# A change to a kernel

A Trainium2 kernel in raw Bass. Each change is traced through the code before it is run; then its result is given, and at the end why.

## The inputs

From the reference program:

~~~python
D_MODEL = 1024
BATCH = 1
SEQ = 256
DEPTH = 1
GRID_W = 64
CTX_LEN = 256
MIX_W = D_MODEL
F_GROUPS = 4
F_DIM = D_MODEL // 8
FOURIER_W = F_GROUPS * F_DIM
GDN_HEADS = 4
GDN_DK = D_MODEL // 8
GDN_DV = D_MODEL // 8
QK_W = GDN_HEADS * GDN_DK
V_W = GDN_HEADS * GDN_DV
IN_W = FOURIER_W + 2 * QK_W + 2 * V_W + 4 * GDN_HEADS
SHORT_CONV = 3
CHUNK = 64
D_FF = ((8 * D_MODEL // 3 + 127) // 128) * 128
EPS = 1e-6
DEPTH_2 = 2
Q_BLOCK = 128
ROPE_BASE = 10000.0
RET_HEADS = 4
RET_DK = 128
RET_DV = 256
RET_QK = RET_HEADS * RET_DK
RET_V = RET_HEADS * RET_DV
LRU_WIDTH = D_MODEL
LRU_BLOCKS = 8
LRU_BW = LRU_WIDTH // LRU_BLOCKS
CONV_W = 4
LRU_C = 8.0
FOX_HEADS = 8
FOX_DH = 128
FOX_W = FOX_HEADS * FOX_DH
D_FF_2 = 4 * D_MODEL
N_BRANCH = 3
SPLITS = (RET_QK, RET_QK, RET_V, RET_V, LRU_WIDTH, LRU_WIDTH, FOX_W, FOX_W, FOX_W, FOX_HEADS, N_BRANCH * D_MODEL)
D_IN = 2 * RET_QK + 2 * RET_V + 2 * LRU_WIDTH + 3 * FOX_W + FOX_HEADS + N_BRANCH * D_MODEL
def setup_inputs(seed=0):
    out = dict(first_inputs(seed))
    for name, value in second_inputs(seed + 1).items():
        if name != "x":
            out[name + "_2"] = value
    return out
def setup_inputs(seed=0):
    import zlib
    import numpy as np
    out = dict(_drawn_inputs(seed))
    spreads = {}
    factors = {'c_ctx': 3.913, 'conv_b_2': 3.066, 'lru_b_a_2': 38.095, 'lru_b_x_2': 8.0, 'ctx': 2.678}
    for name, (base, spread) in spreads.items():
        noise = np.random.default_rng([zlib.crc32(name.encode()), seed]).standard_normal(out[name].shape)
        drawn = base * np.exp(spread * noise) if base else spread * noise
        out[name] = jnp.asarray(drawn.astype(out[name].dtype))
    for name, factor in factors.items():
        out[name] = (out[name] * factor).astype(out[name].dtype)
    return out
~~~

## The kernel

This version passes the check below. Parts that the changes do not touch are left out, as marked.

~~~python
import math
from contextlib import ExitStack
import numpy as np
import concourse.bass as bass
from concourse import mybir
P = 128
D = 1024
KT = D // P
T = 256
TT = T // P
EPS = 1e-6
CH = 2048
RAW = 4
D_FF = 2816
FB = D_FF // P
GRID_W = 64
ROWS = T // GRID_W
# ... lines 18 to 20 left out
N_Q, N_KV, N_UZ = 0, 2, 6
N_OUT1, N_UP, N_DOWN = 10, 14, 36
N_LAYER = 47
(L_FQK, L_FV, L_G2, L_RQK, L_RV, L_LX, L_FOXO, L_LY, L_LRU, L_RG, L_G1, L_G0, L_RETO, L_LRUO, L_WOUT, L_MLP) = (
    0, 8, 12, 16, 20, 24, 28, 32, 36, 37, 41, 45, 49, 53, 57, 61)
LAYER_CH = 93
# ... lines 27 to 36 left out
    first = at
# ... lines 38 to 47 left out
A_TRIL, A_STR, A_LVL, A_CC, A_SC, A_CL, A_SL = 0, 128, 384, 384 + 14 * 128, 384 + 15 * 128, 384 + 16 * 128, 384 + 16 * 128 + 512
# ... lines 49 to 54 left out
def build_program(nc, io, layers=LAYERS):
# ... lines 56 to 61 left out
    with ctx:
# ... lines 63 to 70 left out
        def new(name, shape, dt=f32):
            n = 4
            for s in shape[1:]:
                n *= s
            return at(name, shape, room((n + 31) // 32 * 32), dt)
        raw = new("raw", [P, RAW, CH])
        w_hi = new("w_hi", [P, 2, CH], f32r)
        w_lo = new("w_lo", [P, 2, CH], f32r)
        x = new("x", [P, KT, T])
        room(192)
        F = [room(8192) for _ in range(4)]
        room(64)
        act_hi = [at(f"act_hi{i}", [P, KT, T], F[i], f32r) for i in range(2)]
        act_lo = [at(f"act_lo{i}", [P, KT, T], F[2 + i], f32r) for i in range(2)]
# ... lines 85 to 89 left out
        vec = new("vectors", [P, NV])
        sw = new("small_weights", [P, N_SW])
# ... lines 92 to 97 stand in the diff
        mod = new("mod", [P, 48])
        mod_ctx = new("mod_ctx", [P, 16])
        gs = new("gain_scale", [P, 4, KT])
        eps = new("eps", [P, 1])
        std = new("std", [P, T])
        rstd = new("rstd", [P, T])
        sm = new("smalls", [P, 12, 32])
        room((64 - place[0]) % 256)
        A = [room(8192) for _ in range(7)]
# ... lines 107 to 109 left out
        ps = ctx.enter_context(nc.psum_tensor("ps", [P, 8, 512], f32))
        sems = {}
        def S(name):
            if name not in sems:
                sems[name] = ctx.enter_context(nc.semaphore(name))
            return sems[name]
# ... lines 116 to 121 left out
            def mark(self, ins):
                ins.then_inc(self.sem, 1)
                self.n = self.n + 1
# ... lines 125 to 130 left out
        def bmid(ap, n):
            ap = ap.unsqueeze(1)
            return ap.to_broadcast([ap.shape[0], n, ap.shape[2]])
        def flat(ap):
            s = ap.shape
            return ap if len(s) == 2 else ap.rearrange("p a b -> p (a b)") if len(s) == 3 else ap.rearrange("p a b c -> p (a b c)")
# ... lines 137 to 169 left out
        yfd = at("yfd", [P, 8, T], A[6])
        m1 = at("m1", [P, 4, 2, P], A[2])
        Z = at("Z", [P, 2, 4, 2, P], A[1])
        norm_sq1, norm_h1 = at("norm_sq1", [P, KT, T], A[4]), at("norm_h1", [P, KT, T], A[5])
        xc = at("xc", [P, KT, T], A[3])
# ... lines 175 to 178 left out
        y1 = at("y1", [P, KT, T], A[5])
        h_up = at("h_up", [P, KT, T], F[2])
# ... lines 181 to 188 left out
        y_down = at("y_down", [P, KT, T], F[0])
        sq_down = at("sq_down", [P, KT, T], F[2])
        s01 = at("s01", [P, 2 * KT, T], A[0])
        s0, s1 = s01[:, 0:KT, :], s01[:, KT:2 * KT, :]
        s2, s3, s4, s5, s6 = (at(f"s{i}", [P, KT, T], A[i]) for i in range(2, 7))
        s7, s8 = at("s7", [P, KT, T], R[0]), at("s8", [P, KT, T], R[1])
        a4, a5, a6 = s4, s5, s6
        vtok_f, vtok_r = at("vtok_f", [P, 2, D], A[2]), at("vtok_r", [P, 2, D], R[0])
        mlp_hi = at("mlp_hi", [P, 16, T], A[0], f32r)
        mlp_lo = at("mlp_lo", [P, 16, T], A[2], f32r)
        relu = at("relu", [P, 2, 512], A[6])
        rsq = at("rsq", [P, 2, 512], A[6] + 4096)
        fox_s = at("fox_s", [P, 8, 384], A[4])
# ... lines 202 to 216 stand in the diff
            sp.dma_start(cc[:, :], io["consts_common"]).then_inc(S("cc_loaded"), 16)
            sp.dma_start(x[:, :, :], io["xT"]).then_inc(S("x_loaded"), 16)
            sp.dma_start(xc[:, :, :], io["ctxT"]).then_inc(S("ctx_loaded"), 16)
            for m in range(ADA_FIRST):
                sp.dma_start(ada_first[m], io["ada"][m]).then_inc(S(f"ada_first{m}"), 16)
# ... lines 222 to 231 left out
            with sp.Fori(1, rounds) as i:
                for s in range(RAW):
                    sp.wait_ge(S("chunk_done"), i * RAW + (s - RAW + 1))
                    load(i * RAW + s, s)
# ... lines 236 to 242 stand in the diff
        def _(pool):
# ... lines 244 to 247 left out
                pool.dma_start(ada_raw[:, m % 2, :], io["ada"][m + ADA_FIRST]).then_inc(S(f"ada_loaded{m % 2}"), 16)
# ... lines 249 to 258 stand in the diff
                    return
                if strict:
                    pe.wait_ge(S("evicted"), j)
                elif not isinstance(j, int) or j >= 2:
                    pe.wait_ge(S("evicted"), j - 1)
            def feat_chunk(wp, bank, s, ready=None):
                if ready is not None:
                    pe.wait_ge(S("act_ready"), ready - 1)
                for b in range(2):
                    for k in range(KT):
                        if ready is not None and b == 0 and k == 4:
                            pe.wait_ge(S("act_ready"), ready)
                        o = (b * KT + k) * P
# ... lines 272 to 281 stand in the diff
                return last
            def tok_chunk(wp, bank, s):
# ... lines 284 to 289 left out
            def job(fn, n0, j0, count, s, strict=False):
# ... lines 291 to 294 left out
                if count >= 8:
# ... lines 296 to 302 left out
                    if count % 4:
# ... lines 304 to 325 stand in the diff
            def ada_mm(i, bank, free=None):
                if i > 0:
                    pe.wait_ge(S("ada_out"), i if free is None else free)
# ... lines 329 to 344 left out
            def small_mm(h, col):
                for k in range(KT):
                    strip = k % 4 * 32
                    last = mm(ps[strip:strip + 32, 7, col:col + T], sw_wide[:, k, :], h[:, k, :], start=k < 4, stop=k >= 4)
                return last
# ... lines 350 to 367 left out
                last = mm(ps[:, 5, 2 * c:2 * c + 2], mod_rows[:, c * P:(c + 1) * P], sel[:, 0:2], start=True, stop=True)
# ... lines 369 to 379 stand in the diff
                n = N_KV + c
                begin(n, n)
                bank = n % 2 * 2
                if c == 0:
                    pe.wait_ge(S("evicted"), 2)
# ... lines 385 to 536 left out
            for h in range(HEADS):
                for t in range(2):
# ... lines 539 to 558 stand in the diff
            up(FB // 4 * 4, FB % 4)
            pe.wait_ge(S("mid_ready"), FB - 3)
            for o in range(KT):
                for k in range(FB):
                    i = o * FB + k
                    n, b = N_DOWN + i // 16, i % 16
                    if b == 0:
# ... lines 566 to 587 stand in the diff
                        more = {"ready": ready} if c == 0 and ready is not None else {}
                        fn((n0 + off + c) % 2, (j0 + JL(off) + c) % 2, src, **more).then_inc(S("chunk_done"), 1)
                        if c < len(after) and after[c]:
                            after[c]()
# ... lines 592 to 598 stand in the diff
# ... lines 599 to 658 left out
                def ret_tr():
# ... lines 660 to 662 left out
                    for b in range(8):
                        for t in range(2):
# ... lines 665 to 680 stand in the diff
# ... lines 681 to 686 left out
                last.then_inc(S("chunk_done"), 1)
                pe.wait_ge(S("lru_ev"), 16 * L + 4)
# ... lines 689 to 723 stand in the diff
            def prep(n, s4, s2, o=0):
                if isinstance(n, int):
# ... lines 726 to 735 left out
            def evict(dst, bank, n_done, func=ACT.Copy, scale=1.0, src=None):
                act.wait_ge(S("chunk_done"), n_done + 1)
                act_(dst, ps[:, bank, :] if src is None else src, func, scale=scale).then_inc(S("evicted"), 1)
            def job(n0, j0, count, dst, func=ACT.Copy, scale=1.0, sl=slice(0, 512), hook=None):
# ... lines 740 to 751 left out
                if looped:
                    with act.Fori(0, looped // 4) as i:
# ... lines 754 to 774 stand in the diff
                    act_(hi[:, 4 * hf:4 * hf + 4, :], src[:, 4 * hf:4 * hf + 4, :], ACT.Copy).then_inc(S("split_hi"), 1)
# ... lines 776 to 788 left out
# ... lines 789 to 806 stand in the diff
                act.wait_ge(S("chunk_done"), n + 1)
# ... lines 808 to 868 left out
            act_(m1[:, :, :, :].rearrange("p (a g) m n -> p a (g m n)", a=2), ps[:, 4:6, :], ACT.Copy).then_inc(S("four_ev"), 1)
            act.wait_ge(S("four_mm"), 2)
            act_(Z[:, :, :, :, :].rearrange("p t (a g) m n -> p (t a) (g m n)", a=2), ps[:, 4:8, :], ACT.Copy)\
                .then_inc(S("four_ev"), 1)
# ... lines 873 to 888 stand in the diff
                if not (first and c < 2):
                    act.wait_ge(S("evicted"), i + (J_UP + c - 1))
# ... lines 891 to 912 left out
            for c in range(FB % 4):
                up_steps(FB // 4 * 4, c)
            up_silu(FB // 4 * 4, FB % 4)
# ... lines 916 to 935 stand in the diff
                    for c in range(4):
                        n = n0 + off + c
                        prep(n + 2, (n + 2) % RAW, n % 2)
                        evict(dst(c), (j0 + JL(off) + c) % 2, n)
                        if c < len(after) and after[c]:
                            after[c]()
                def to(t):
                    return lambda c: flat(t[:, 2 * c:2 * c + 2, :])
# ... lines 944 to 1034 left out
                group(L_G0, to(s4), [ret_gates, hi_of(sp_ + 3, s3, act_hi[0])])
                group(L_RETO, to(s3), [gelu, tanh_gate(s5, "g1_tanh", j0 + JL(L_G1) + 4), tanh_gate(s4, "g0_tanh", j0 + JL(L_RETO)),
# ... lines 1037 to 1049 stand in the diff
                        evict(relu[:, s, :], s, i + (n + c), ACT.Relu)
                        act.wait_ge(S("mlp_sq"), e + 1)
# ... lines 1052 to 1065 stand in the diff
            tt, ts, stt = nc.vector.tensor_tensor, nc.vector.tensor_scalar, nc.vector.scalar_tensor_tensor
            red = nc.vector.tensor_reduce
            def prep(n, s4, s2):
                if isinstance(n, int) and n >= total:
                    return
                dve.wait_ge(S("hi_ready"), n + 1)
                tt(w_lo[:, s2, :], raw[:, s4, :], w_hi[:, s2, :].bitcast(f32), ALU.subtract).then_inc(S("lo_ready"), 1)
            def job(n0, count, hook=None):
                def four(i, m):
                    for c in range(m):
                        n = n0 + c + 2
                        prep(i + n, n % RAW, n % 2)
                        if hook:
                            hook(i, c)
                looped = loop_part(n0, count)
                if looped:
                    with dve.Fori(0, looped // 4) as i:
                        four(i * 4, 4)
                for r in range(looped, count, 4):
                    four(r, min(4, count - r))
            def rs(k, src, dst):
                dve.wait_ge(S("norm_std"), k + 1)
                nc.vector.reciprocal(rstd[:, :], std[:, :]).then_inc(S("norm_rstd"), 1)
                dve.wait_ge(S("norm_rstd"), k + 1)
                marks = []
                for hf in range(2):
                    o = slice(4 * hf, 4 * hf + 4)
                    order.mark(tt(dst[:, o, :], src[:, o, :], bmid(rstd[:, :], 4), ALU.mult))
                    marks.append(order.n)
                return marks
            def split_lo(e, src, hi, lo):
                for hf in range(2):
# ... lines 1098 to 1126 stand in the diff
                order(nc.vector.reciprocal(t1, t1))
# ... lines 1128 to 1145 left out
            marks = [rs(0, x, norm_h1)]
# ... lines 1147 to 1151 left out
            tt(mod[:, 0:16], both[:, 0, :], V("b_ada", 16), ALU.add).then_inc(S("mods_done"), 1)
            dve.wait_ge(S("mods_done"), 1)
# ... lines 1154 to 1162 stand in the diff
                .then_inc(S("sw_wide"), 1)
# ... lines 1164 to 1346 left out
            order(nc.vector.reciprocal(sm[:, 5, 0:8], sm[:, 5, 0:8]))
# ... lines 1348 to 1372 stand in the diff
            UP_MARKS = 8
# ... lines 1374 to 1426 left out
            up_lo(FB, FB % 2)
# ... lines 1428 to 1440 stand in the diff
                tt(sm[:, 3, 0:8], sm[:, 6, 8:16], v("lam", 8), ALU.max).then_inc(S("lam_abs"), 1)
# ... lines 1442 to 1445 left out
                dve.wait_ge(S("ada_out"), 20 + 12 * L)
# ... lines 1447 to 1453 stand in the diff
# ... lines 1454 to 1457 left out
                def group(off, after=(), n0=n0):
                    for c in range(4):
                        n = n0 + off + c
                        prep(n + 2, (n + 2) % RAW, n % 2)
                        for f in (after[c] if c < len(after) else ()):
                            f()
# ... lines 1464 to 1612 left out
                group(L_G0, [[], [ret_y], [lo_of(sp_ + 3, s3, 0)], [gelu_a, gelu_b]])
# ... lines 1614 to 1626 stand in the diff
                        dve.wait_ge(S("evicted"), i + (j + c + 1))
                        tt(rsq[:, s, :], relu[:, s, :], relu[:, s, :], ALU.mult).then_inc(S("mlp_sq"), 1)
                        dve.wait_ge(S("mlp_hi"), e + 1)
                        b = bass.ds((i + c) * 2, 2)
# ... lines 1631 to 1650 stand in the diff
# ... lines 1651 to 1662 left out
        group, second = i // (2 * size), i % (2 * size) >= size
# ... lines 1664 to 1670 left out
    norm = 1.0 / math.sqrt(T * P)
# ... lines 1672 to 1676 left out
    half = P // 2
# ... lines 1678 to 1708 left out
    for L in range(LAYERS):
        g = lambda name: np.asarray(a[name])[L]
        w = g("w_in_2")
        cut = np.cumsum([0, 512, 512, 1024, 1024, 1024, 1024, 1024, 1024, 1024, 8, 3072])
# ... lines 1713 to 1719 left out
        for hf in range(2):
# ... lines 1721 to 1733 left out
    for L in range(LAYERS):
# ... lines 1735 to 1746 left out
    for L in range(LAYERS):
# ... lines 1748 to 1765 left out
~~~

## The check

Each version is built for the chip and then run in the instruction-level simulator with its race detector on. The run must end, and the outputs must be finite and agree with the reference within bounds. A version can fail by a data race, a semaphore race, a deadlock, NaN or inf, wrong values, a read of memory that it has not written, or a refusal by the build. The simulator fills memory that was never written with NaN and refuses most reads of bytes that still belong to an earlier tile.

## Change 1, to the kernel above

~~~diff
--- before.py
+++ after.py
@@ -92,6 +92,7 @@
         sw_wide = new("small_wide", [P, KT, 32])
         cs = new("silu_c", [P, 3, KT])
         cth = new("silu_c_tanh", [P, 3 * KT])
+        junk = new("junk", [P, 1])
         cs32 = new("silu_c_wide", [P, KT, 32])
         sel = new("strip_rows", [P, 32])
         mod_raw = new("mod_raw", [P, 3, 48])
@@ -202,15 +203,15 @@
         fox_pt = at("fox_pt", [P, 8, 384], A[0])
         MAT_BANK = (4, 1)
         J_OUT1, J_UP, J_DOWN = 10, 14, 36
-        J_LAYER = 44
+        J_LAYER = 40
         def JL(o):
             return o if o <= L_LRU else o - 1
-        LAYER_J = 92
+        LAYER_J = 80
         def loop_part(n0, count):
             k = count // 4 * 4 - (4 if n0 + count + 2 > total and count % 4 == 0 else 0)
             return k if k >= 8 else 0
         def source(e):
-            return e if e < 4 else 4 + (e - 4) // 7 * 6 + ((e - 4) % 7 - ((e - 4) % 7 > 1))
+            return 0 if e == 0 else 1 + (e - 1) // 5 * 4 + (e - 1) % 5 - 1
         @block.sync
         def _(sp):
             sp.dma_start(vec[:, :], io["vecs"]).then_inc(S("vec_loaded"), 16)
@@ -236,7 +237,7 @@
             for n in range(rounds * RAW, total):
                 sp.wait_ge(S("chunk_done"), n - RAW + 1)
                 load(n, n % RAW)
-            sp.wait_ge(S("x_new"), 2 * (2 + 2 * layers))
+            sp.wait_ge(S("x_new"), 4 * (2 + 2 * layers))
             sp.dma_start(io["out"], x[:, :, :]).then_inc(S("stored"), 16)
             sp.wait_ge(S("stored"), 16)
         @block.gpsimd
@@ -249,10 +250,10 @@
         @block.tensor
         def _(pe):
             mm, tr = nc.tensor.matmul, nc.tensor.transpose
-            def mm3(out, ah, al, bh, bl, first, last):
-                mm(out, ah, bh, start=first, stop=False)
-                mm(out, ah, bl, start=False, stop=False)
-                return mm(out, al, bh, start=False, stop=last)
+            def mm3(out, ah, al, bh, bl, first, last, shared=False):
+                mm(out, ah, bh, start=first, stop=False, skip_group_check=shared)
+                mm(out, ah, bl, start=False, stop=False, skip_group_check=shared)
+                return mm(out, al, bh, start=False, stop=last, skip_group_check=shared)
             def begin(n, j, strict=False):
                 pe.wait_ge(S("lo_ready"), n + 1)
                 if j is None:
@@ -272,10 +273,22 @@
                         last = mm3(ps[:, bank, b * T:(b + 1) * T], w_hi[:, wp, o:o + P], w_lo[:, wp, o:o + P],
                                    act_hi[s][:, k, :], act_lo[s][:, k, :], k == 0, k == KT - 1)
                 return last
-            def up_chunk(wp, slot, bank):
+            def mod_chunk(wp, bank, s, m):
                 for k in range(KT):
+                    pe.wait_ge(S("mod_lo"), 8 * m + k + 1)
+                    for b in range(2):
+                        o = (b * KT + k) * P
+                        last = mm3(ps[:, bank, b * T:(b + 1) * T], w_hi[:, wp, o:o + P], w_lo[:, wp, o:o + P],
+                                   act_hi[s][:, k, :], act_lo[s][:, k, :], k + b == 0, k == KT - 1, shared=True)
+                return last
+            def up_chunk(wp, slot, bank, m=None):
+                for k in range(KT):
+                    if m is not None:
+                        pe.wait_ge(S("up_h"), k + 1)
                     mm(ps[:, bank, 0:T], raw[:, slot, k * P:(k + 1) * P], h_up[:, k, :], start=k == 0, stop=k == KT - 1)
                 for k in range(KT):
+                    if m is not None:
+                        pe.wait_ge(S("mod_lo"), 8 * m + k + 1)
                     o = (KT + k) * P
                     last = mm3(ps[:, bank, T:2 * T], w_hi[:, wp, o:o + P], w_lo[:, wp, o:o + P],
                                act_hi[1][:, k, :], act_lo[1][:, k, :], k == 0, k == KT - 1)
@@ -304,22 +317,23 @@
                         four(count // 4 * 4, count % 4)
                 else:
                     four(0, count)
-            def deep_chunk(wp, bank, s, ready=None):
+            def deep_chunk(wp, c, hf, ready=None):
                 for k in range(16):
                     if ready is not None and k >= 10 and k % 2 == 0:
                         pe.wait_ge(S("mlp_ready"), ready - 7 + k // 2)
-                    last = mm3(ps[:, bank, 0:T], w_hi[:, wp, k * P:(k + 1) * P], w_lo[:, wp, k * P:(k + 1) * P],
-                               mlp_hi[:, k, :], mlp_lo[:, k, :], k == 0, k == 15)
+                    last = mm3(ps[:, 2 + c // 2, c % 2 * T:c % 2 * T + T], w_hi[:, wp, k * P:(k + 1) * P],
+                               w_lo[:, wp, k * P:(k + 1) * P], mlp_hi[:, k, :], mlp_lo[:, k, :],
+                               k == 0 and hf == 0 and c % 2 == 0, k == 15 and hf == 1, shared=True)
                 return last
-            def norm_half(k, sq, hf):
-                pe.wait_ge(S("norm_sq"), 2 * k + hf + 1)
-                for b in range(4 * hf, 4 * hf + 4):
+            def norm_part(k, sq, q):
+                pe.wait_ge(S("norm_sq"), 4 * k + q + 1)
+                for b in (2 * q, 2 * q + 1):
                     last = mm(ps[:, 7, 0:T], omean, sq[:, b, :], start=b == 0, stop=b == KT - 1)
-                if hf == 1:
+                if q == 3:
                     last.then_inc(S("norm_ms"), 1)
             def norm(k, sq):
-                norm_half(k, sq, 0)
-                norm_half(k, sq, 1)
+                for q in range(4):
+                    norm_part(k, sq, q)
             def keep_warm(n, bank=6):
                 for _ in range(n):
                     mm(ps[:, bank, :], ident, cc[:, :], start=True, stop=True)
@@ -369,11 +383,12 @@
             last.then_inc(S("mod_mm"), 1)
             ada(0, 4)
             ada(1, 6)
-            pe.wait_ge(S("act_ready"), 2)
-            job(feat_chunk, N_Q, 0, 2, 1)
+            begin(N_Q, 0)
+            mod_chunk(N_Q % 2, 0, 1, 0).then_inc(S("chunk_done"), 1)
+            job(feat_chunk, N_Q + 1, 1, 1, 1)
             ada(2, 4)
             pe.wait_ge(S("sw_wide"), 1)
-            pe.wait_ge(S("act_ready"), 4)
+            pe.wait_ge(S("mod_lo"), 16)
             small_mm(xc, 0)
             small_mm(norm_h1, T).then_inc(S("ab_rows_mm"), 1)
             for c in range(4):
@@ -539,20 +554,24 @@
                     last = tr(ps[:, 6 + h // 2, h % 2 * T + t * P:h % 2 * T + t * P + P], o_tok[:, t, h, :], ident)
             last.then_inc(S("o_tr"), 1)
             ada(29, 2)
-            pe.wait_ge(S("act_ready"), 6)
-            job(feat_chunk, N_OUT1, J_OUT1, 3, 1, strict=True)
-            norm_half(2, norm_sq1, 0)
-            job(feat_chunk, N_OUT1 + 3, J_OUT1 + 3, 1, 1)
-            norm_half(2, norm_sq1, 1)
+            pe.wait_ge(S("act_ready"), 2)
+            pe.wait_ge(S("evicted"), J_OUT1)
+            for c in range(4):
+                begin(N_OUT1 + c, None)
+                feat_chunk((N_OUT1 + c) % 2, c, 1).then_inc(S("chunk_done"), 1)
+                if c > 0:
+                    norm_part(2, norm_sq1, c - 1)
+            norm_part(2, norm_sq1, 3)
             ada(30, 4)
             norm(3, norm_sq1)
             ada(31, 5)
-            pe.wait_ge(S("act_ready"), 8)
             def up(i, m):
                 for c in range(m):
+                    first = isinstance(i, int) and i == 0
                     pe.wait_ge(S("lo_ready"), i + (N_UP + c + 1))
-                    pe.wait_ge(S("evicted"), i + (J_UP + c - 3) if not isinstance(i, int) or i > 0 else J_UP)
-                    up_chunk((N_UP + c) % 2, (N_UP + c) % RAW, c % 4).then_inc(S("chunk_done"), 1)
+                    pe.wait_ge(S("evicted"), J_UP if first else i + (J_UP + c - 3))
+                    more = {"m": 2} if first and c == 0 else {}
+                    up_chunk((N_UP + c) % 2, (N_UP + c) % RAW, c % 4, **more).then_inc(S("chunk_done"), 1)
             up(0, 4)
             with pe.Fori(1, FB // 4) as i:
                 up(i * 4, 4)
@@ -566,22 +585,23 @@
                         pe.wait_ge(S("lo_ready"), n + 1)
                     if o == 0 and k >= FB - 3:
                         pe.wait_ge(S("mid_ready"), k + 1)
-                    if k == 0:
-                        pe.wait_ge(S("evicted"), J_DOWN + (o - 1 if o >= 1 else 0))
-                    last = mm3(ps[:, o % 2, 0:T], w_hi[:, n % 2, b * P:(b + 1) * P], w_lo[:, n % 2, b * P:(b + 1) * P],
+                    if o == 0 and k == 0:
+                        pe.wait_ge(S("evicted"), J_DOWN)
+                    last = mm3(ps[:, 2 + o // 2, o % 2 * T:o % 2 * T + T], w_hi[:, n % 2, b * P:(b + 1) * P], w_lo[:, n % 2, b * P:(b + 1) * P],
                                mid_hi1[:, k, :], mid_lo1[:, k, :], k == 0, k == FB - 1)
-                    if b == 15:
+                    if o % 2 == 1 and k == FB - 1:
+                        last.then_inc(S("down_done"), 1)
+                    elif b == 15:
                         last.then_inc(S("chunk_done"), 1)
-                if o == 5:
-                    norm_half(4, sq_down, 0)
-            norm_half(4, sq_down, 1)
-            keep_warm(9)
+                if o % 2 == 0 and o >= 2:
+                    norm_part(4, sq_down, o // 2 - 1)
+            norm_part(4, sq_down, 3)
+            keep_warm(4)
             for L in range(layers):
                 n0, j0 = N_LAYER + L * LAYER_CH, J_LAYER + L * LAYER_J
-                ns, ar = 5 + 4 * L, 8 + 14 * L
-                keep_warm(6)
+                ns, ar = 5 + 4 * L, 2 + 10 * L
                 norm(ns, a6)
-                keep_warm(9)
+                keep_warm(4)
                 def group(fn, off, src, after=(), ready=None, n0=n0, j0=j0):
                     for c in range(4):
                         begin(n0 + off + c, j0 + JL(off) + c)
@@ -592,7 +612,8 @@
                 nlf = sm[:, 1, 0:16].rearrange("p (t h) -> p t h", t=2)
                 def ff_rows():
                     pe.wait_ge(S("sw_wide"), 2 + L)
-                    small_mm(a5, 0).then_inc(S("ff_rows_mm"), 1)
+                    pe.wait_ge(S("ff_h"), L + 1)
+                    small_mm(a6, 0).then_inc(S("ff_rows_mm"), 1)
                 def ff():
                     pe.wait_ge(S("ff_rows"), L + 1)
                     small_tr(rows, 2, 8).then_inc(S("ff_mm"), 1)
@@ -665,16 +686,18 @@
                             last = tr(ps[:, 4 + b // 2, b % 2 * T + t * P:b % 2 * T + t * P + P],
                                       o_[:, t, b // 2, b % 2 * P:b % 2 * P + P], ident)
                     last.then_inc(S("ret_tr"), 1)
-                group(feat_chunk, L_FQK, 1, ready=ar + 2)
+                begin(n0 + L_FQK, j0 + L_FQK)
+                mod_chunk((n0 + L_FQK) % 2, (j0 + L_FQK) % 2, 1, 3 + 2 * L).then_inc(S("chunk_done"), 1)
+                job(feat_chunk, n0 + L_FQK + 1, j0 + L_FQK + 1, 3, 1)
                 group(feat_chunk, L_FQK + 4, 1)
                 group(tok_chunk, L_FV, 1, [ff_rows, ff])
                 group(feat_chunk, L_G2, 1, [None, None, cum, lambda: fox_scores(0)])
                 group(feat_chunk, L_RQK, 1, [lambda: fox_scores(4)])
                 group(tok_chunk, L_RV, 1, [None, None, lambda: fox_tr(0), lambda: fox_tr(4)])
                 group(feat_chunk, L_LX, 1, [fox_out, rope])
-                group(feat_chunk, L_FOXO, 0, [None, ret_scores, ret_out], ready=ar + 4)
+                group(feat_chunk, L_FOXO, 0, [None, ret_scores, ret_out], ready=ar + 2)
                 group(feat_chunk, L_LY, 1)
-                pe.wait_ge(S("act_ready"), ar + 6)
+                pe.wait_ge(S("act_ready"), ar + 4)
                 n = n0 + L_LRU
                 begin(n, j0 + JL(L_LRU), strict=True)
                 pe.wait_ge(S("ret_o"), L + 1)
@@ -689,35 +712,37 @@
                 group(feat_chunk, L_RG, 1)
                 group(feat_chunk, L_G1, 1, [None, None, ret_tr])
                 group(feat_chunk, L_G0, 1)
-                group(feat_chunk, L_RETO, 0, ready=ar + 8)
-                group(feat_chunk, L_LRUO, 0, ready=ar + 10)
-                group(feat_chunk, L_WOUT, 1, [None, None, lambda: norm_half(ns + 1, a6, 0)], ready=ar + 12)
-                norm_half(ns + 1, a6, 1)
-                keep_warm(6)
+                group(feat_chunk, L_RETO, 0, ready=ar + 6)
+                group(feat_chunk, L_LRUO, 0, ready=ar + 8)
+                for c in range(4):
+                    n, j = n0 + L_WOUT + c, j0 + JL(L_WOUT) + c
+                    begin(n, j if c < 2 else None)
+                    feat_chunk(n % 2, c, 1, ready=ar + 10 if c == 0 else None).then_inc(S("chunk_done"), 1)
+                    if c > 0:
+                        norm_part(ns + 1, a6, c - 1)
+                norm_part(ns + 1, a6, 3)
+                keep_warm(4)
                 norm(ns + 2, a6)
-                keep_warm(9)
+                keep_warm(4)
                 for hf in range(2):
                     n = n0 + L_MLP + 16 * hf
-                    j = j0 + JL(L_MLP) + 16 * hf
+                    j = j0 + JL(L_MLP) + 8 * hf
                     if hf == 0:
                         begin(n, j)
-                        feat_chunk(n % 2, j % 2, 1, ready=ar + 14).then_inc(S("chunk_done"), 1)
+                        mod_chunk(n % 2, j % 2, 1, 4 + 2 * L).then_inc(S("chunk_done"), 1)
                         job(feat_chunk, n + 1, j + 1, 3, 1)
                         job(feat_chunk, n + 4, j + 4, 4, 1)
                     else:
                         job(feat_chunk, n, j, 8, 1)
                     all_ready = 8 * (2 * L + hf + 1)
                     pe.wait_ge(S("mlp_ready"), all_ready - 3)
-                    begin(n + 8, j + 8)
-                    deep_chunk((n + 8) % 2, (j + 8) % 2, 1, ready=all_ready).then_inc(S("chunk_done"), 1)
-                    job(deep_chunk, n + 9, j + 9, 3, 1)
-                    if hf == 0:
-                        job(deep_chunk, n + 12, j + 12, 4, 1)
-                    else:
-                        job(deep_chunk, n + 12, j + 12, 2, 1)
-                        norm_half(ns + 3, a6, 0)
-                        job(deep_chunk, n + 14, j + 14, 2, 1)
-                norm_half(ns + 3, a6, 1)
+                    for c in range(8):
+                        begin(n + 8 + c, None)
+                        deep_chunk((n + 8 + c) % 2, c, hf, ready=all_ready if c == 0 else None).then_inc(S("chunk_done"), 1)
+                        if hf == 1 and c % 2 == 0 and c >= 2:
+                            norm_part(ns + 3, a6, c // 2 - 1)
+                norm_part(ns + 3, a6, 3)
+                keep_warm(4)
         @block.scalar
         def _(act):
             act_ = nc.scalar.activation
@@ -754,21 +779,29 @@
                         four(i * 4, 4)
                 for r in range(looped, count, 4):
                     four(r, min(4, count - r))
-            def square(src, sq, hf, sem, n):
-                o = slice(4 * hf, 4 * hf + 4)
-                act.wait_ge(S(sem), n)
-                act_(sq[:, o, :], src[:, o, :], ACT.Square).then_inc(S("norm_sq"), 1)
-            def norm(k, src, sq, first=None, second=None):
-                if second is None:
-                    for hf in range(2):
-                        o = slice(4 * hf, 4 * hf + 4)
-                        act_(sq[:, o, :], src[:, o, :], ACT.Square).then_inc(S("norm_sq"), 1)
-                else:
-                    if first is not None:
-                        square(src, sq, 0, *first)
-                    square(src, sq, 1, *second)
+            def sqrt_table():
+                act_(junk[:, :], eps[:, :], ACT.Sqrt)
+            def square(src, sq, q, sem=None, n=None):
+                if sem is not None:
+                    act.wait_ge(S(sem), n)
+                act_(sq[:, 2 * q:2 * q + 2, :], src, ACT.Square).then_inc(S("norm_sq"), 1)
+            def root(k):
                 act.wait_ge(S("norm_ms"), k + 1)
                 act_(std[:, :], ps[:, 7, 0:T], ACT.Sqrt, bias=eps[:, :]).then_inc(S("norm_std"), 1)
+            def norm_x(k, src, sq, first=None):
+                for q in range(4):
+                    more = () if first is None else ("x_new", first + q)
+                    square(src[:, 2 * q:2 * q + 2, :], sq, q, *more)
+                root(k)
+            def two(ap):
+                return ap.rearrange("p (b t) -> p b t", b=2)
+            def mod_hi(m, src, sh, hi):
+                for b in range(KT):
+                    act.wait_ge(S("mod_pre"), 8 * m + b + 1)
+                    if sh is None:
+                        act_(hi[:, b, :], src[:, b, :], ACT.Copy).then_inc(S("mod_hi"), 1)
+                    else:
+                        act_(hi[:, b, :], src[:, b, :], ACT.Identity, bias=sh[:, b:b + 1]).then_inc(S("mod_hi"), 1)
             def split(e, src, hi):
                 for hf in range(2):
                     act.wait_ge(S("split_src"), 2 * source(e) + hf + 1)
@@ -789,18 +822,18 @@
             act_(cth[:, :], vec[:, 0:3 * KT], ACT.Tanh, scale=0.5).then_inc(S("c_tanh"), 1)
             act.wait_ge(S("eps_set"), 1)
             act.wait_ge(S("x_loaded"), 16)
-            norm(0, x, norm_sq1)
+            norm_x(0, x, norm_sq1)
             act.wait_ge(S("norm_rstd"), 1)
             act.wait_ge(S("ctx_loaded"), 16)
-            norm(1, xc, norm_sq1)
+            norm_x(1, xc, norm_sq1)
             act.wait_ge(S("mod_rows_mm"), 1)
             act_(mod_rows[:, :].rearrange("p (a b) -> p a b", a=4), ps[:, 1:5, :], ACT.Copy).then_inc(S("mod_rows_ev"), 1)
             prep(0, 0, 0)
             prep(1, 1, 1)
             ada(0, 4)
-            split(0, norm_h1, act_hi[1])
+            mod_hi(0, norm_h1, None, act_hi[1])
             ada(1, 6)
-            split(1, xc, act_hi[0])
+            mod_hi(1, xc, None, act_hi[0])
             for c in range(2):
                 n = N_Q + c
                 prep(n + 2, (n + 2) % RAW, n % 2)
@@ -873,16 +906,25 @@
             act.wait_ge(S("four_mm"), 3)
             act.wait_ge(S("o_ss"), 1)
             act_(yfd[:, 0:4, :].rearrange("p (a b) t -> p a (b t)", a=2), ps[:, 4:6, :], ACT.Copy).then_inc(S("split_src"), 1)
-            split(2, yfd, act_hi[1])
+            split(0, yfd, act_hi[1])
             ada(29, 2)
-            job(N_OUT1, J_OUT1, 2, lambda i: flat(y1[:, 2 * i:2 * i + 2, :]))
-            square(y1, norm_sq1, 0, "evicted", J_OUT1 + 2)
-            job(N_OUT1 + 2, J_OUT1 + 2, 2, lambda i: flat(y1[:, 2 * i + 4:2 * i + 6, :]))
-            norm(2, y1, norm_sq1, second=("evicted", J_OUT1 + 4))
+            for c in range(4):
+                n = N_OUT1 + c
+                if c < 3:
+                    prep(n + 2, (n + 2) % RAW, n % 2)
+                else:
+                    sqrt_table()
+                square(two(ps[:, c, :]), norm_sq1, c, "chunk_done", n + 1)
+            root(2)
+            prep(N_OUT1 + 5, (N_OUT1 + 5) % RAW, (N_OUT1 + 5) % 2)
             ada(30, 4)
-            norm(3, x, norm_sq1, ("x_new", 1), ("x_new", 2))
+            norm_x(3, x, norm_sq1, 1)
+            for b in range(KT):
+                act.wait_ge(S("mod_pre"), 16 + b + 1)
+                act_(h_up[:, b, :], norm_h1[:, b, :], ACT.Identity, bias=mod[:, 24 + b:25 + b]).then_inc(S("up_h"), 1)
+                act.wait_ge(S("up_h"), b + 1)
+                act_(act_hi[1][:, b, :], h_up[:, b, :], ACT.Copy).then_inc(S("mod_hi"), 1)
             ada(31, 5)
-            split(3, h_up, act_hi[1])
             def up_steps(i, c):
                 n, s, e, first = N_UP + c, c % 2, i + c, isinstance(i, int) and i == 0
                 act.wait_ge(S("chunk_done"), i + (n + 1))
@@ -916,20 +958,26 @@
             outs = 0
             for c in range(11):
                 n = N_DOWN + c
-                prep(n + 2, (n + 2) % RAW, n % 2)
-                while outs < KT and (outs * FB + FB - 1) // 16 == c:
-                    evict(y_down[:, outs, :], outs % 2, n, src=ps[:, outs % 2, 0:T])
+                if c < 9:
+                    prep(n + 2, (n + 2) % RAW, n % 2)
+                elif c == 9:
+                    sqrt_table()
+                while outs < 4 and (2 * outs * FB + 2 * FB - 1) // 16 == c:
+                    square(two(ps[:, 2 + outs, :]), sq_down, outs, "down_done", outs + 1)
                     outs += 1
-                    if outs == 4:
-                        square(y_down, sq_down, 0, "evicted", J_DOWN + 4)
-            norm(4, y_down, sq_down, second=("evicted", J_DOWN + 8))
+            root(4)
+            for n in (N_LAYER, N_LAYER + 1):
+                prep(n, n % RAW, n % 2)
             for L in range(layers):
                 n0, j0 = N_LAYER + L * LAYER_CH, J_LAYER + L * LAYER_J
-                ns, sp_ = 5 + 4 * L, 4 + 7 * L
+                ns, sp_ = 5 + 4 * L, 5 * L
                 if L == 0:
                     act.dma_start(cu[:, 0:N_CB], io["consts_b"]).then_inc(S("consts_b"), 16)
-                norm(ns, x, a6, ("x_new", 4 * L + 3), ("x_new", 4 * L + 4))
-                split(sp_, a5, act_hi[1])
+                norm_x(ns, x, a6, 5 + 8 * L)
+                mod_hi(3 + 2 * L, a5, mod[:, 0:8], act_hi[1])
+                for b in range(KT):
+                    ins = act_(a6[:, b, :], a5[:, b, :], ACT.Identity, bias=mod[:, b:b + 1])
+                ins.then_inc(S("ff_h"), 1)
                 act.wait_ge(S("lam_abs"), L + 1)
                 act_(sm[:, 3, 0:8], sm[:, 3, 0:8], ACT.Exp, scale=-1.0).then_inc(S("lam_exp"), 1)
                 def group(off, dst, after=(), n0=n0, j0=j0):
@@ -1037,13 +1085,20 @@
                                        hi_of(sp_ + 4, s2, act_hi[0])])
                 group(L_LRUO, to(s7))
                 split(sp_ + 5, s0, act_hi[1])
-                group(L_WOUT, to(s5), [None, lambda: square(a5, a6, 0, "evicted", j0 + JL(L_WOUT) + 2)])
-                norm(ns + 1, a5, a6, second=("evicted", j0 + JL(L_MLP)))
-                norm(ns + 2, x, a6, ("x_new", 4 * L + 5), ("x_new", 4 * L + 6))
-                split(sp_ + 6, a5, act_hi[1])
+                for c in range(4):
+                    n = n0 + L_WOUT + c
+                    if c < 3:
+                        prep(n + 2, (n + 2) % RAW, n % 2)
+                    else:
+                        sqrt_table()
+                    square(two(ps[:, c, :]), a6, c, "chunk_done", n + 1)
+                root(ns + 1)
+                prep(n0 + L_MLP + 1, (n0 + L_MLP + 1) % RAW, (n0 + L_MLP + 1) % 2)
+                norm_x(ns + 2, x, a6, 9 + 8 * L)
+                mod_hi(4 + 2 * L, a5, mod[:, 24:32], act_hi[1])
                 for hf in range(2):
                     n = n0 + L_MLP + 16 * hf
-                    j = j0 + JL(L_MLP) + 16 * hf
+                    j = j0 + JL(L_MLP) + 8 * hf
                     def mlp_steps(i, c, n=n, j=j, hf=hf):
                         s = (j + c) % 2
                         e = 8 * (2 * L + hf) + i + c
@@ -1052,14 +1107,18 @@
                         act_(mlp_hi[:, bass.ds((i + c) * 2, 2), :], rsq[:, s, :].rearrange("p (b t) -> p b t", b=2), ACT.Copy)\
                             .then_inc(S("mlp_hi"), 1)
                     job(n, j, 8, None, hook=mlp_steps)
-                    if hf == 0:
-                        job(n + 8, j + 8, 8, lambda i: a4[:, bass.ds(i, 1), :], sl=slice(0, T))
-                    else:
-                        job(n + 8, j + 8, 4, lambda i: a5[:, i:i + 1, :], sl=slice(0, T))
-                        job(n + 12, j + 12, 1, lambda i: a5[:, i + 4:i + 5, :], sl=slice(0, T))
-                        square(a5, a6, 0, "y_sum", 2 * L + 1)
-                        job(n + 13, j + 13, 3, lambda i: a5[:, i + 5:i + 6, :], sl=slice(0, T))
-                norm(ns + 3, a5, a6, second=("y_sum", 2 * L + 2))
+                    for c in range(8):
+                        m = n + 8 + c
+                        last = hf == 1 and c >= 6
+                        if not last:
+                            prep(m + 2, (m + 2) % RAW, m % 2)
+                        elif c == 6:
+                            sqrt_table()
+                        if hf == 1 and c % 2 == 1:
+                            square(two(ps[:, 2 + c // 2, :]), a6, c // 2, "chunk_done", m + 1)
+                root(ns + 3)
+                for m in (n0 + LAYER_CH, n0 + LAYER_CH + 1):
+                    prep(m, m % RAW, m % 2)
         @block.vector
         def _(dve):
             order = Order(dve, "dve_order")
@@ -1098,29 +1157,43 @@
                     o = slice(4 * hf, 4 * hf + 4)
                     dve.wait_ge(S("split_hi"), 2 * e + hf + 1)
                     tt(lo[:, o, :], src[:, o, :], hi[:, o, :].bitcast(f32), ALU.subtract).then_inc(S("act_ready"), 1)
-            def modulate(k, e, src, dst, g, sh, hi, lo):
-                scale_shift(rs(k, src, dst), e, dst, g, sh, hi, lo)
-            def scale_shift(marks, e, dst, g, sh, hi, lo):
-                for b in range(KT):
-                    if b % 4 == 0:
-                        dve.wait_ge(S("dve_order"), marks[b // 4])
-                    ins = ts(dst[:, b, :], dst[:, b, :], g[:, b:b + 1], sh[:, b:b + 1], ALU.mult, ALU.add)
-                    if b % 4 == 3:
-                        ins.then_inc(S("split_src"), 1)
-                    else:
-                        order.mark(ins)
-                dve.wait_ge(S("split_src"), 2 * source(e) + 2)
-                split_lo(e, dst, hi, lo)
-            def residual(k, y, g):
-                marks = rs(k, y, y)
-                for b in range(KT):
-                    if b % 4 == 0:
-                        dve.wait_ge(S("dve_order"), marks[b // 4])
-                    ins = stt(x[:, b, :], y[:, b, :], g[:, b:b + 1], x[:, b, :], ALU.mult, ALU.add)
-                    if b % 4 == 3:
-                        ins.then_inc(S("x_new"), 1)
-                    else:
-                        order.mark(ins)
+            def root_done(k):
+                dve.wait_ge(S("norm_std"), k + 1)
+                nc.vector.reciprocal(rstd[:, :], std[:, :]).then_inc(S("norm_rstd"), 1)
+                dve.wait_ge(S("norm_rstd"), k + 1)
+            def pipe(m, pre, lo):
+                for b in range(KT + 2):
+                    if b < KT:
+                        pre(b).then_inc(S("mod_pre"), 1)
+                    if b >= 2:
+                        dve.wait_ge(S("mod_hi"), 8 * m + b - 1)
+                        lo(b - 2).then_inc(S("mod_lo"), 1)
+                dve.wait_ge(S("mod_lo"), 8 * m + 8)
+            def modulate(k, m, src, tmp, g, sh, hi, lo):
+                root_done(k)
+                pipe(m, lambda b: stt(tmp[:, b, :], src[:, b, :], g[:, b:b + 1], rstd[:, :], ALU.mult, ALU.mult),
+                     lambda b: stt(lo[:, b, :], tmp[:, b, :], sh[:, b:b + 1], hi[:, b, :].bitcast(f32), ALU.add, ALU.subtract))
+            def scale_shift(m, h, g, sh, hi, lo):
+                pipe(m, lambda b: ts(h[:, b, :], h[:, b, :], g[:, b:b + 1], sh[:, b:b + 1], ALU.mult, ALU.add),
+                     lambda b: tt(lo[:, b, :], h[:, b, :], hi[:, b, :].bitcast(f32), ALU.subtract))
+            def residual(k, i, bank, tmp, g):
+                root_done(k)
+                j = {0: J_OUT1, 1: J_DOWN}[i] if i < 2 else J_LAYER + (i - 2) // 2 * LAYER_J + (JL(L_WOUT) if i % 2 == 0 else LAYER_J - 4)
+                def scaled(q):
+                    tt(tmp[:, 2 * q:2 * q + 2, :], ps[:, bank + q, :].rearrange("p (b t) -> p b t", b=2), bmid(rstd[:, :], 2), ALU.mult)\
+                        .then_inc(S("evicted"), 1)
+                scaled(0)
+                for q in range(4):
+                    if q < 3:
+                        scaled(q + 1)
+                    dve.wait_ge(S("evicted"), j + q + 1)
+                    for b in (2 * q, 2 * q + 1):
+                        ins = stt(x[:, b, :], tmp[:, b, :], g[:, b:b + 1], x[:, b, :], ALU.mult, ALU.add)
+                        if b % 2 == 1:
+                            ins.then_inc(S("x_new"), 1)
+                        else:
+                            order.mark(ins)
+                dve.wait_ge(S("x_new"), 4 * i + 4)
             def softplus(dst, z, e, m, n):
                 t1, t2 = sm[:, 11, 0:n], z
                 order(ts(t1, e, 2.0, None, ALU.add))
@@ -1154,9 +1227,10 @@
             order(stt(gs[:, 0, :], mod_ctx[:, 8:16], 1.0, V("g_pre_mix", KT), ALU.add, ALU.mult))
             order(stt(gs[:, 1, :], mod[:, 8:16], 1.0, V("g_pre_mix", KT), ALU.add, ALU.mult))
             prep(0, 0, 0)
-            scale_shift(marks[0], 0, norm_h1, gs[:, 1, :], mod[:, 0:8], act_hi[1], act_lo[1])
+            dve.wait_ge(S("dve_order"), marks[1][1])
+            scale_shift(0, norm_h1, gs[:, 1, :], mod[:, 0:8], act_hi[1], act_lo[1])
             prep(1, 1, 1)
-            scale_shift(marks[1], 1, xc, gs[:, 0, :], mod_ctx[:, 0:8], act_hi[0], act_lo[0])
+            scale_shift(1, xc, gs[:, 0, :], mod_ctx[:, 0:8], act_hi[0], act_lo[0])
             dve.wait_ge(S("small_loaded"), 2 * 16)
             order(nc.vector.memset(sw_wide[:, :, :], 0.0))
             nc.vector.tensor_copy(sw_wide[:, :, 0:16], sw[:, SW_AB:SW_AB + 128].rearrange("p (k c) -> p k c", k=KT))\
@@ -1348,25 +1422,26 @@
             o3 = o_tok[:, :, :, :].rearrange("p t h n -> p (t h) n")
             tt(o3, o3, bc(sm[:, 5, 0:8], P), ALU.mult).then_inc(S("o_norm"), 1)
             dve.wait_ge(S("o_tr"), 1)
-            dve.wait_ge(S("split_src"), 5)
+            dve.wait_ge(S("split_src"), 1)
             stt(yfd[:, 4:8, :], ps[:, 6:8, :].rearrange("p a (b t) -> p (a b) t", b=2), V("g_gdn"), th_z[:, :, :],
                 ALU.mult, ALU.mult).then_inc(S("split_src"), 1)
-            dve.wait_ge(S("split_src"), 6)
-            split_lo(2, yfd, act_hi[1], act_lo[1])
+            dve.wait_ge(S("split_src"), 2)
+            split_lo(0, yfd, act_hi[1], act_lo[1])
             dve.wait_ge(S("ada_out"), 2)
             tt(mod[:, 16:24], mod_raw[:, 0, 16:24], V("b_ada", 8, 16), ALU.add).then_inc(S("mods_done"), 1)
             dve.wait_ge(S("mods_done"), 2)
             order(tt(gs[:, 0, :], mod[:, 16:24], V("g_post_mix", KT), ALU.mult))
-            job(N_OUT1, 4)
-            residual(2, y1, gs[:, 0, :])
+            job(N_OUT1, 3)
             dve.wait_ge(S("ada_out"), 8)
             tt(mod[:, 24:48], mod_raw[:, 0, 24:48], V("b_ada", 24, 24), ALU.add).then_inc(S("mods_done"), 1)
             dve.wait_ge(S("mods_done"), 3)
             order(stt(gs[:, 1, :], mod[:, 32:40], 1.0, V("g_pre_ffn", KT), ALU.add, ALU.mult))
             order(tt(gs[:, 2, :], mod[:, 40:48], V("g_post_ffn", KT), ALU.mult))
-            dve.wait_ge(S("x_new"), 2)
-            modulate(3, 3, x, h_up, gs[:, 1, :], mod[:, 24:32], act_hi[1], act_lo[1])
-            dve.wait_ge(S("act_ready"), 8)
+            residual(2, 0, 0, y1, gs[:, 0, :])
+            prep(N_UP + 1, (N_UP + 1) % RAW, (N_UP + 1) % 2)
+            root_done(3)
+            pipe(2, lambda b: stt(norm_h1[:, b, :], x[:, b, :], gs[:, 1, b:b + 1], rstd[:, :], ALU.mult, ALU.mult),
+                 lambda b: tt(act_lo[1][:, b, :], h_up[:, b, :], act_hi[1][:, b, :].bitcast(f32), ALU.subtract))
             nc.vector.memset(gpad[:, :, :, :], 0.0).then_inc(S("gpad_zero"), 1)
             order(nc.vector.memset(sw_wide[:, :, 8:16], 0.0))
             base = order.n
@@ -1428,13 +1503,12 @@
             up_silu_a(FB, (FB - 1) % 2)
             up_silu_b((FB - 1) % 2, (FB - 1) % 4, order.n)
             up_lo(FB + 1, (FB - 1) % 2)
-            job(N_DOWN, 11)
-            residual(4, y_down, gs[:, 2, :])
-            dve.wait_ge(S("x_new"), 4)
+            job(N_DOWN, 9)
+            residual(4, 1, 2, y_down, gs[:, 2, :])
             for L in range(layers):
                 n0 = N_LAYER + L * LAYER_CH
                 j0 = J_LAYER + L * LAYER_J
-                ns, sp_ = 5 + 4 * L, 4 + 7 * L
+                ns, sp_ = 5 + 4 * L, 5 * L
                 v = lambda name, n=1, i=0: V(name, n, i, L)
                 order(ts(sm[:, 6, 8:16], v("lam", 8), -1.0, None, ALU.mult))
                 order(ts(sm[:, 6, 0:8], sm[:, 6, 8:16], 0.0, None, ALU.max))
@@ -1447,7 +1521,9 @@
                 tt(mod[:, :], mod_raw[:, 1 + L, :], v("b_ada", 48), ALU.add).then_inc(S("mods_done"), 1)
                 dve.wait_ge(S("mods_done"), 4 + L)
                 order(stt(gs[:, 0, :], mod[:, 8:16], 1.0, v("g_pre_mix", KT), ALU.add, ALU.mult))
-                modulate(ns, sp_, x, a5, gs[:, 0, :], mod[:, 0:8], act_hi[1], act_lo[1])
+                for n in (n0, n0 + 1):
+                    prep(n, n % RAW, n % 2)
+                modulate(ns, 3 + 2 * L, x, a5, gs[:, 0, :], mod[:, 0:8], act_hi[1], act_lo[1])
                 order(tt(gs[:, 0, :], mod[:, 16:24], v("g_post_mix", KT), ALU.mult))
                 order(stt(gs[:, 1, :], mod[:, 32:40], 1.0, v("g_pre_mlp", KT), ALU.add, ALU.mult))
                 order(tt(gs[:, 2, :], mod[:, 40:48], v("g_post_mlp", KT), ALU.mult))
@@ -1614,13 +1690,13 @@
                 group(L_RETO, [[lru_u], [gelu_c], [lru_scan], [lru_y, lo_of(sp_ + 4, s2, 0)]])
                 group(L_LRUO, [[ret_gated], [ret_merge], [lru_merge(0)], [lru_merge(1)]])
                 split_lo(sp_ + 5, s0, act_hi[1], act_lo[1])
-                group(L_WOUT)
-                residual(ns + 1, a5, gs[:, 0, :])
-                dve.wait_ge(S("x_new"), 4 * L + 6)
-                modulate(ns + 2, sp_ + 6, x, a5, gs[:, 1, :], mod[:, 24:32], act_hi[1], act_lo[1])
+                job(n0 + L_WOUT, 3)
+                residual(ns + 1, 2 + 2 * L, 0, a5, gs[:, 0, :])
+                prep(n0 + L_MLP + 1, (n0 + L_MLP + 1) % RAW, (n0 + L_MLP + 1) % 2)
+                modulate(ns + 2, 4 + 2 * L, x, a5, gs[:, 1, :], mod[:, 24:32], act_hi[1], act_lo[1])
                 for hf in range(2):
                     n = n0 + L_MLP + 16 * hf
-                    j = j0 + JL(L_MLP) + 16 * hf
+                    j = j0 + JL(L_MLP) + 8 * hf
                     def mlp_steps(i, c, j=j, hf=hf):
                         s = (j + c) % 2
                         e = 8 * (2 * L + hf) + i + c
@@ -1631,20 +1707,8 @@
                         tt(mlp_lo[:, b, :], rsq[:, s, :].rearrange("p (b t) -> p b t", b=2), mlp_hi[:, b, :].bitcast(f32),
                            ALU.subtract).then_inc(S("mlp_ready"), 1)
                     job(n, 8, hook=mlp_steps)
-                    if hf == 0:
-                        job(n + 8, 8)
-                    else:
-                        for half in range(2):
-                            if half == 0:
-                                job(n + 8, 5)
-                            else:
-                                job(n + 13, 3)
-                            o = slice(4 * half, 4 * half + 4)
-                            dve.wait_ge(S("evicted"), j0 + LAYER_J - 4 + 4 * half)
-                            tt(a5[:, o, :], a5[:, o, :], a4[:, o, :], ALU.add).then_inc(S("y_sum"), 1)
-                dve.wait_ge(S("y_sum"), 2 * L + 2)
-                residual(ns + 3, a5, gs[:, 2, :])
-                dve.wait_ge(S("x_new"), 4 * L + 8)
+                    job(n + 8, 8 if hf == 0 else 6)
+                residual(ns + 3, 3 + 2 * L, 2, a5, gs[:, 2, :])
         return print_left
 def _constants():
     i = np.arange(P)
~~~

### Trace

1. Hunks in order.
- `junk` [P,1] is allocated.
- `J_LAYER` goes 44→40, `LAYER_J` 92→80, and `source` is renumbered.
- The store waits for four `x_new` per residual.
- `mm3` gains `shared`.
- New `mod_chunk`; `up_chunk` gains waits on `up_h` and `mod_lo`.
- `deep_chunk` accumulates over both halves in banks 2 to 5.
- `norm_part` uses quarters on `norm_sq`.
- PE: N_Q, OUT1 (banks 0 to 3), up, down (banks 2 to 5, new semaphore `down_done`), and the layer's FQK, WOUT and MLP.
- ACT: squares read PSUM directly, `sqrt_table`, `mod_hi`, `ff_h`, and preps for the next stage moved later.
- DVE: `pipe`, `modulate`, `residual` reading PSUM and now incrementing `evicted`, `job(..., 3)` and `job(N_DOWN, 9)`, and the layer preps.

2. `junk` takes 32 padded bytes, and the next `room((64 - place[0]) % 256)` realigns, so growth is at most 256 bytes. `sqrt_table` reads `eps`, which ACT has already waited for through `eps_set`. Closed.

3. Are the eviction constants consistent? OUT1's four `scaled` calls increment `evicted` from 10 to 14, which is J_UP. Up adds 22, giving 36. Down adds four, giving 40 = J_LAYER. Per layer, JL(61) = 60, then 8 + 8 for the MLP chunks, then 4 `scaled`, giving 80 = LAYER_J. In `residual`, i = 2 gives J_LAYER + 56 and i = 3 gives J_LAYER + 76. These agree.

4. Does `mod_chunk` lose a partial sum in its shared bank? Only `k + b == 0` starts. The Trainium skill's PSUM page says the first flagged matmul clears the written bits of the whole bank, so the b = 1 columns find a clear bit, overwrite at k = 0, and then add. Both halves accumulate after that. Closed.

5. `deep_chunk`: c = 0, hf = 0 starts bank 2; c = 1 does not start and overwrites on clear bits. c = 2, 4 and 6 start banks 3, 4 and 5. In hf = 1 nothing starts, so it adds. PE's other work there is in banks 0 and 1 and norm bank 7. ACT's square of bank 2 waits for `chunk_done` m + 1 at c = 1, when PE has moved to bank 3. Holds.

6. Do WOUT's banks collide with old readers? For L = 0, c = 0: j = 96, so `begin` waits for `evicted >= 95`, which covers bank 0's eviction 94. c = 1 waits for 96. c = 2 and 3 use banks 2 and 3 after all of that. MLP's first chunk is j = 100, waits for 99, and bank 0 was read by `scaled(0)`, which raised 97. Closed.

7. `norm_sq` counts: four increments for each of k = 0, 1, 2 and so on. `norm_part(2, ..., 0)` waits for 9, and ACT's first OUT1 square makes it 9 after chunk 10. ACT prepares chunks 12, 13 and 14 at c = 0 to 2, then 15 after `root(2)`. DVE does `job(N_OUT1, 3)`, also up to 14, then `prep(N_UP + 1)` = 15. They match.

8. The down stage. The increments are now:
`if o % 2 == 1 and k == FB - 1: last.then_inc(S("down_done"), 1)`
`elif b == 15: last.then_inc(S("chunk_done"), 1)`.
Can both conditions hold on one matmul? With FB = 22, i = o·22 + k and b = i % 16:
- o = 1, k = 21: i = 43, b = 11.
- o = 3: i = 87, b = 7.
- o = 5: i = 131, b = 3.
- o = 7: i = 175, b = 15.

At o = 7 both hold. The first branch wins, and the `elif` is skipped.

9. The consequence for the count. Down chunks 36 to 46 should each raise `chunk_done`. The b == 15 positions are i = 15, 31, ..., 159, 175. Ten of them increment and the eleventh, i = 175, increments `down_done` instead. `chunk_done` is therefore 46 after the down stage where chunk numbering needs 47. No later printed line adds the missing one: `norm_part` raises `norm_ms`, and `keep_warm` raises nothing.

10. Does the down stage itself finish? ACT's squares wait for `down_done` 1 to 4, and all four arrive. `norm_part(4, ..., 3)` follows, then `root(4)`. DVE's `residual(4, 1, 2, ...)` completes. This stage ends.

11. The next use. ACT runs `for n in (N_LAYER, N_LAYER + 1): prep(n, ...)`, that is 47 and 48. `prep(48)` rewrites w slot 0, last read by chunk 46. The lines of ACT's `prep` that hold its wait are left out. If it waits for chunk 46 to be done, the value is 47, and 46 is all there is. ACT would stop there, before `norm_x(5, ...)`, and PE would stop at `norm(ns, a6)` on `norm_sq`.

12. Suppose instead that this hidden wait lets ACT through. Does a printed line still stop the run? PE's chunk 47 raises `chunk_done` to 47, while `evict` for it does `act.wait_ge(S("chunk_done"), n_done + 1)` = 48. PE's chunk 48 needs only `evicted >= 40`, so PE runs one chunk ahead and supplies 48. This lag persists through the ordinary groups, because `begin` allows one outstanding eviction.

13. At L_LRU, n = 47 + 36 = 83 and `begin(n, j0 + JL(L_LRU), strict=True)` waits for `evicted >= 76`, which includes the eviction of chunk 82. That eviction waits for `chunk_done >= 83`. Chunks before 83 have supplied 82, and the 83rd can come only from chunk 83, which is behind PE's own wait. That is a cycle on every schedule.

14. Could the lag cause a race earlier? Every wait on `chunk_done` is met one chunk later than meant, so readers and overwriters become more conservative, and none becomes early. The sync loads are delayed one chunk, and with four raw slots that does not free bytes too soon.

15. `modulate` in brief. `pipe` at b = 2 waits for `mod_hi` 8m + 1, and ACT raises it after `mod_pre` 8m + 1, so there is no cycle. `stt` takes `tmp`, `sh` and `hi` from SBUF, and `scaled` has one PSUM input and one SBUF input, which the skill's PSUM page permits. `ff_h` is raised after ACT's last write to `a6`, and ACT runs in order, so it closes `ff_rows`.

16. Weighing. The counts, banks and operands traced elsewhere hold. The missing increment at i = 175 is fixed by arithmetic and does not depend on timing. The forecast is that the run stops at the entry to the first layer, in `prep(48)`, or at the latest at the strict wait of L_LRU. No race or bad value is expected before then.

Verdict before the run: it deadlocks (chance of passing: 3 in 100).

### Result

The version deadlocked.

~~~text
DeadlockException: Deadlock detected!
simulate(): machine quiescent with 53 timeline(s) still parked — deadlock:
  core 0 I-14225: parked on SemWait { wait: SyncWait { sync_type: semaphore, id: 117, ant_name: Some("chunk_done"), wait_mode: sem_ge_imm, wait_value: Some(47), wait_reg: None }, receive_overhead_ns: 8 }
  core 0 I-17337: parked on SemWait { wait: SyncWait { sync_type: semaphore, id: 199, ant_name: Some("hi_ready"), wait_mode: sem_ge_imm, wait_value: Some(49), wait_reg: None }, receive_overhead_ns: 7 }
[cut]
~~~

## Trying a fix

Steps 8 to 11 found it: `hi_ready` 49 is DVE's wait in `prep(48)`, and `chunk_done` 47 is likely ACT's wait for chunk 46. The message is cut. Matmul 175 must raise `chunk_done`; its square can wait for that same count instead of `down_done` 4.

~~~diff
--- before.py
+++ after.py
@@ -590,8 +590,8 @@
                     last = mm3(ps[:, 2 + o // 2, o % 2 * T:o % 2 * T + T], w_hi[:, n % 2, b * P:(b + 1) * P], w_lo[:, n % 2, b * P:(b + 1) * P],
                                mid_hi1[:, k, :], mid_lo1[:, k, :], k == 0, k == FB - 1)
-                    if o % 2 == 1 and k == FB - 1:
+                    if b == 15:
+                        last.then_inc(S("chunk_done"), 1)
+                    elif o % 2 == 1 and k == FB - 1:
                         last.then_inc(S("down_done"), 1)
-                    elif b == 15:
-                        last.then_inc(S("chunk_done"), 1)
                 if o % 2 == 0 and o >= 2:
                     norm_part(4, sq_down, o // 2 - 1)
@@ -964,5 +964,6 @@
                     sqrt_table()
                 while outs < 4 and (2 * outs * FB + 2 * FB - 1) // 16 == c:
-                    square(two(ps[:, 2 + outs, :]), sq_down, outs, "down_done", outs + 1)
+                    done = ("down_done", outs + 1) if outs < 3 else ("chunk_done", n + 1)
+                    square(two(ps[:, 2 + outs, :]), sq_down, outs, *done)
                     outs += 1
             root(4)
~~~

Eleven down chunks now raise `chunk_done` to 47, and the fourth square, reached at c = 10 with n = 46, waits for exactly 47. The first three squares keep `down_done` 1 to 3, raised at matmuls 43, 87 and 131. No space is added. The layer has not run yet, so a fault in left-out lines, such as a reader of `a6` or the renumbered `source`, may still show; passing is more likely than not. Chance of passing: 72 in 100.

The patched version passed the check.

The pass bears out that the missing `chunk_done` increment at matmul 175 was the fault: the patched version ends with outputs in bounds. It cures the fault and adds no order, since the fourth square still waits for matmul 175; `down_done` now stops at 3, and no printed wait asks for more. By the printed code the first hunk alone would leave that square waiting for `down_done` 4, which would never come. The two hunks were tested only together, and the doubts about `a6` and `source` rested on left-out readers. The patched version was not run on a chip.

## Why change 1 failed

A wait for at least a count needs that many increments, so an `if`/`elif` that picks one of two semaphores leaves the other one short wherever both conditions hold, which is a fault where a wait counts on the skipped increment. The rule is from the code. The earlier kernel had a plain `if b == 15` with no competing branch. A chip should hang too, since the only later increments of the semaphore are behind the blocked engines; chip behaviour is not run.

The trace in hindsight. The forecast was right, and steps 8 and 9 decided it. Step 11 rested on the left-out wait inside ACT's `prep`; the parked values support its reading. Steps 12 and 13 followed a fallback in case that wait let ACT through; their sums recount correctly, but the run stopped earlier, so that cycle was not reached. The patched version's pass supports the closures on banks, counts and `mod_chunk` in the simulator only.

To carry over. When a second semaphore is added to a loop as an `if`/`elif` beside an existing increment, compute every index at which both conditions hold, the last trip above all, and recount the semaphore that loses against the waits on it.
